# A change to a kernel

A Trainium2 kernel in Tile for eight cores. Each change is traced through the code before it is run; then its result is given, and at the end why.

## The inputs

From the reference program:

~~~python
D_MODEL = 1024
BATCH = 1
SEQ = 256
DEPTH = 2
CHUNK = 64
N_MIXERS = 2
N_ATTN_LAYERS = (DEPTH + 1) // 2
N_HGRN_LAYERS = DEPTH // 2
A_HEADS = 8
A_HEAD_DIM = D_MODEL // (2 * A_HEADS)
A_QK_WIDTH = A_HEADS * 2 * A_HEAD_DIM
A_V_WIDTH = A_HEADS * 2 * A_HEAD_DIM
Q_BLOCK = 128
ROT_DIM = A_HEAD_DIM // 4
ROPE_THETA = 500000.0
H_EXPAND = 128
H_HEADS = D_MODEL // H_EXPAND
H_WIDTH = H_HEADS * H_EXPAND
H_VDIM = H_WIDTH // H_HEADS
N_EXPERTS = 64
N_GROUPS = 8
TOPK_GROUP = 4
TOP_K = 8
EXPERT_FF = D_MODEL // 4
ROUTED_SCALE = 2.5
MOE_BLOCK = 256
ALPHA = (2 * DEPTH) ** 0.25
BETA = (8 * DEPTH) ** -0.25
LN_EPS = 1e-5
kernel_name = "hybrid_diffattn_hgrn2_moe_deepnorm"
~~~

The reference program's inputs, by name, type and shape, before any split over the cores:

~~~text
x: bfloat16 [1, 256, 1024]
attn_w_in: bfloat16 [1, 1024, 3072]
attn_w_out: bfloat16 [1, 1024, 1024]
attn_lambda: bfloat16 [1, 4, 64]
attn_subln: bfloat16 [1, 128]
hgrn_w_in: bfloat16 [1, 1024, 4096]
hgrn_w_out: bfloat16 [1, 1024, 1024]
hgrn_lower_bounds: bfloat16 [2, 1024]
hgrn_norm: bfloat16 [1, 128]
moe_router: bfloat16 [2, 1024, 64]
moe_router_bias: bfloat16 [2, 64]
moe_w_gate_up: bfloat16 [2, 64, 1024, 512]
moe_w_down: bfloat16 [2, 64, 256, 1024]
shared_w_gate_up: bfloat16 [2, 1024, 512]
shared_w_down: bfloat16 [2, 256, 1024]
ln_gain: bfloat16 [2, 2, 1024]
ln_bias: bfloat16 [2, 2, 1024]
~~~

## The kernel

This version passes the check below. Parts that the changes do not touch are left out, as marked.

~~~python
import math
import numpy as np
import ml_dtypes
import concourse.bass as bass
from concourse import mybir
BF = mybir.dt.bfloat16
H16 = mybir.dt.float16
F32 = mybir.dt.float32
ALU = mybir.AluOpType
AF = mybir.ActivationFunctionType
AXL = mybir.AxisListType
AX = ("core_a", "core_b", "hbm")
GROUPS = [list(range(8))]
S, D, CH = 256, 1024, 64
CAP = 64
ALPHA = 4.0 ** 0.25
LN_EPS = 1e-5
LAM_INIT = 0.8 - 0.6 * math.exp(0.0)
NLEV = 8
def input_shard_spec():
    return {
        "attn_w_out": (None, AX, None),
        "hgrn_w_out": (None, AX, None),
        "hgrn_lower_bounds": (None, AX),
        "moe_w_gate_up": (None, AX, None, None),
        "moe_w_down": (None, AX, None, None),
    }
def _bf(a):
    return np.ascontiguousarray(a, dtype=np.float32).astype(ml_dtypes.bfloat16)
def _consts():
# ... lines 31 to 33 left out
    R = np.zeros((128, 128), np.float32)
# ... lines 35 to 66 left out
    c["iota"] = _bf(np.tile(np.arange(1, CAP + 1, dtype=np.float32), (128, 1)))
    a0 = np.zeros((128, NLEV, 128), np.float32)
    a1 = np.zeros((128, NLEV, 128), np.float32)
    msk = np.zeros((128, NLEV, 128), np.float32)
# ... lines 71 to 73 left out
    a1[:, 0, :] = s_ <= t_
    for L in range(1, NLEV):
        h = 128 >> L
        blk_s, blk_t = s_ // (2 * h), t_ // (2 * h)
        ref = blk_t * 2 * h + h - 1
        up = t_ > ref
        aa = np.where(up, (s_ > ref) & (s_ <= t_), (s_ > t_) & (s_ <= ref))
        a0[:, L, :] = aa
        a1[:, L, :] = aa
        msk[:, L - 1, :] = (blk_s == blk_t) & (s_ <= ref) & (t_ > ref)
    msk[:, NLEV - 1, :] = np.eye(128)
    c["aL"] = _bf(np.concatenate([a0, a1[:, :1]], 1).reshape(128, -1))
    c["lmask"] = _bf(msk.reshape(128, -1))
    return c
PACK = ("mk", "ones", "sel", "lnm", "tri", "iota")
def kernel(tc, ins, outs):
    nc = tc.nc
    out = outs[0]
    V, A, P, T, SP = nc.vector, nc.scalar, nc.gpsimd, nc.tensor, nc.sync
    NW = 8
    SYNC = mybir.DependencyInfo(mybir.DependencyClass.Sync, mybir.DependencyReason.DATA)
    NOSYNC = mybir.DependencyInfo(mybir.DependencyClass.NoSync, mybir.DependencyReason.DATA)
    def after(insts, dep, info=SYNC):
        if dep is None:
            return
        for i in insts:
            tc.add_manual_dep(i.ins, dep.ins.name, info, reason="order")
    with tc.tile_pool(name="cst", bufs=1) as cst, tc.tile_pool(name="wk", bufs=1) as wk, \
            tc.tile_pool(name="wt", bufs=NW) as wt, \
            tc.tile_pool(name="ps", bufs=2, space=bass.MemoryType.PSUM) as ps:
        def psA(name):
            return ps.tile([128, 512], F32, name=name, tag="psA")
        def psB(name):
            return ps.tile([128, 512], F32, name=name, tag="psB")
        def psC(name):
            return ps.tile([128, 512], F32, name=name, tag="psC")
        def psD(name):
            return ps.tile([128, 512], F32, name=name, tag="psD")
        pid = SP.partition_id()
        C = {}
        cd = _consts()
        def pack(keys, nm, eng):
            arr = np.concatenate([cd[k] for k in keys], 1)
            h = nc.inline_tensor(np.ascontiguousarray(arr), name="c_" + nm)
            t = cst.tile(list(arr.shape), F32 if arr.dtype == np.float32 else BF, name="k_" + nm)
            i = eng.dma_start(out=t[:], in_=h[:])
            o = 0
            for k in keys:
                C[k] = t[:, o:o + cd[k].shape[1]]
                o += cd[k].shape[1]
            return i
        pack(("idb", "bj", "rotT"), "id", SP)
        xn = wk.tile([128, 2, 1024], BF, name="xn", tag="got")
        lnp = wk.tile([4, 8, 256], BF, name="lnp", tag="agb", bufs=2)
        A.dma_start(out=lnp[:, 0:4, :], in_=ins["ln_gain"].rearrange("l i (j c) -> j (l i) c", j=4))
        A.dma_start(out=lnp[:, 4:8, :], in_=ins["ln_bias"].rearrange("l i (j c) -> j (l i) c", j=4))
        wqkv = wk.tile([128, 8, 3, 128], BF, name="wqkv", tag="win")
        def load_qkv(j):
            SP.dma_start(out=wqkv[:, :, j, :],
                         in_=ins["attn_w_in"][0, :, bass.ds(pid * 128 + j * 1024, 128)].rearrange("(k p) n -> p k n", p=128))
        SP.dma_start(out=xn[:, 0], in_=ins["x"][0, 0:128, :])
        SP.dma_start(out=xn[:, 1], in_=ins["x"][0, 128:256, :])
        lamp = wk.tile([128, 256], BF, name="lamp")
        SP.dma_start(out=lamp[:], in_=ins["attn_lambda"][0].flatten().unsqueeze(0).to_broadcast([128, 256]))
        subg = wk.tile([128, 1], BF, name="subg")
# ... lines 139 to 144 left out
        wrb = wk.tile([128, 2, 8, 64], BF, name="wrb")
# ... lines 146 to 149 left out
        def wslot(key):
            if key not in wex:
                wex[key] = (wt.tile([128, 8, 512], BF, name="wgu", tag="wgu"), wt.tile([128, 2, 1024], BF, name="wdn", tag="wdn"))
            return wex[key]
        def expert_piece(l, u, w):
            if u < 36:
                e, j = divmod(u, 6)
            else:
                e, j = (6 + (u - 36) // 4, (u - 36) % 4) if u < 44 else (6 + (u - 44) // 2, 4 + (u - 44) % 2)
            gu, dn = wslot((l, e))
            if j < 4:
                return SP.dma_start(out=gu[:, 2 * j:2 * (j + w), :],
                                    in_=ins["moe_w_gate_up"][l, e, 256 * j:256 * (j + w), :].rearrange("(k p) n -> p k n", p=128))
            return SP.dma_start(out=dn[:, j - 4:j - 4 + w, :],
                                in_=ins["moe_w_down"][l, e, 128 * (j - 4):128 * (j - 4 + w), :].rearrange("(k p) n -> p k n", p=128))
        def stream(l, n, gate=None):
            n = min(n, 48 - pieces[l])
            while n > 0:
                w = 2 if n > 1 and pieces[l] % 2 == 0 else 1
                i = expert_piece(l, pieces[l], w)
                pieces[l] += w
                n -= w
                after([i], gate)
        def load_shared_full(l, js, gate=None):
            gu, dn = wslot((l, "s"))
            r = [SP.dma_start(out=gu[:, 4 * j:4 * j + 4, :], in_=ins["shared_w_gate_up"][l, 512 * j:512 * j + 512, :]
                              .rearrange("(k p) n -> p k n", p=128)) if j < 2 else
                 SP.dma_start(out=dn[:], in_=ins["shared_w_down"][l].rearrange("(k p) n -> p k n", p=128)) for j in js]
            after(r, gate)
        def load_shared(l, gate=None):
            gu = wk.tile([128, 8, 2, 32], BF, name="wsgu", tag="wsgu")
            dn = wk.tile([32, 1024], BF, name="wsd", tag="wsd")
            r = []
            for j in range(2):
                r.append(SP.dma_start(out=gu[:, :, j, :], in_=ins["shared_w_gate_up"][l, :, bass.ds(pid * 32 + 256 * j, 32)]
                                      .rearrange("(k p) n -> p k n", p=128)))
            r.append(SP.dma_start(out=dn[:], in_=ins["shared_w_down"][l, bass.ds(pid * 32, 32), :]))
            wsh[l] = (gu, dn)
            after(r, gate)
        def load_hgrn_cols(whin, js, gate):
            r = []
            for j in js:
                r.append(SP.dma_start(out=whin[:, :, j, :],
                                      in_=ins["hgrn_w_in"][0, :, bass.ds(pid * 128 + j * 1024, 128)].rearrange("(k p) n -> p k n", p=128)))
            after(r, gate)
        wout_a = wk.tile([128, 1024], BF, name="wout_a", tag="wout")
# ... lines 196 to 199 left out
        rbias = wk.tile([32, 2, 64], BF, name="rbias")
        SP.dma_start(out=rbias[:], in_=ins["moe_router_bias"][:, :].unsqueeze(0).to_broadcast([32, 2, 64]))
        xo = wk.tile([128, 256], BF, name="xo")
# ... lines 203 to 205 left out
        lbn = wk.tile([128, 2, 128], BF, name="lbn")
        SP.dma_start(out=lbn[:], in_=ins["hgrn_lower_bounds"][:, :].unsqueeze(0).to_broadcast([128, 2, 128]))
        ng = wk.tile([128, 1], BF, name="ng")
# ... lines 209 to 212 left out
        mhalf = cst.tile([128, 1], F32, name="mhalf")
        V.memset(mhalf[:], -0.5)
        zer = cst.tile([128, 512], BF, name="zer")
        V.memset(zer[:], 0.0)
        def warm(n, first=None, width=512):
            pw = psC("pw")
            for i in range(n):
                m = T.matmul(pw[:, 0:width], lhsT=zer[:, 0:128], rhs=zer[:, 0:width], start=True, stop=True)
                if i == 0:
                    after([m], first, NOSYNC)
            return m
        idh = cst.tile([128, 128], H16, name="idh")
        idf = cst.tile([128, 128], F32, name="idf")
        V.tensor_copy(idh[:], C["idb"])
        lnm = cst.tile([128, 128], F32, name="lnm")
        P.tensor_copy(idf[:], C["idb"])
        lng = wk.tile([128, 8, 256], BF, name="lng")
        wg = cst.tile([128, 2, 2, 8, 64], H16, name="wg")
        bWm = cst.tile([32, 2, 2, 64], F32, name="bWm")
        toks = cst.tile([1, 16], F32, name="toks")
        rb2 = cst.tile([32, 2, 64], F32, name="rb2")
        hN = cst.tile([128, 128], F32, name="hN")
        cN = cst.tile([128, 128], F32, name="cN")
        lcol = cst.tile([128, 5, 2, 4], F32, name="lcol")
        def prep_rows(rows, first):
            for i in rows:
                pb = psD("pb")
                m = T.matmul(pb[:], lhsT=C["bj"][0:4, :], rhs=lnp[:, 2 * i:2 * i + 2, :], start=True, stop=True)
                after([m], first, NOSYNC)
                if i % 2 == 0:
                    A.copy(lng[:, 2 * i:2 * i + 2, :], pb[:].rearrange("p (a c) -> p a c", a=2))
                else:
                    V.tensor_copy(lng[:, 2 * i:2 * i + 2, :], pb[:].rearrange("p (a c) -> p a c", a=2))
        def prep_cols(first):
            for n, r in enumerate((0, 4, 2, 6, 5)):
                ptb = ps.tile([128, 256], BF, name="ptbb", tag="psB")
                for c in range(2):
                    m = T.transpose(ptb[:, c * 128:(c + 1) * 128], lng[:, r, c * 128:(c + 1) * 128], C["idb"])
                    after([m], first, NOSYNC)
                A.copy(lcol[:, n], ptb[:].rearrange("p (c j t) -> p c j t", c=2, j=4)[:, :, :, 0])
        def prep_router(l, first=None):
            w32 = wk.tile([128, 4, 2, 64], F32, name="w32", tag="sm0")
            i0 = P.tensor_tensor(w32[:], wrb[:, l].rearrange("p (j c) n -> p j c n", c=2),
                            lcol[:, 2 * l].rearrange("p c j -> p j c").unsqueeze(3).to_broadcast([128, 4, 2, 64]), op=ALU.mult)
            w3 = w32[:].rearrange("p j c n -> p (j c) n")
            after([i0], first, NOSYNC)
            P.tensor_copy(wg[:, l, 0], w3)
            P.tensor_tensor(wg[:, l, 1], w3, wg[:, l, 0], op=ALU.subtract)
        def prep_bias(l, first):
            if True:
                for i in range(2):
                    bc = wk.tile([128, 2, 4, 32], BF, name="bc", tag="bc", bufs=2)
                    i_bc = A.copy(bc[:], lcol[:, 2 * l + i].unsqueeze(3).to_broadcast([128, 2, 4, 32]))
                    plb = psD("plb")
                    for k in range(8):
                        m = T.matmul(plb[0:32, 0:64], lhsT=bc[:, k % 2, k // 2, :], rhs=wrb[:, l, k, :], start=k == 0, stop=k == 7)
                        if k == 0:
                            after([m], first, NOSYNC)
                            after([i_bc], first, NOSYNC)
                    A.copy(bWm[:, l, i], plb[0:32, 0:64])
        def prep_lb(first):
            after([P.tensor_tensor(hN[:], lbn[:, 1], lbn[:, 0], op=ALU.subtract)], first, NOSYNC)
            A.activation(hN[:], hN[:], AF.Tanh, scale=0.5)
            P.tensor_scalar(cN[:], hN[:], 0.25, 0.75, op0=ALU.mult, op1=ALU.add)
            P.tensor_scalar(hN[:], hN[:], -0.25, 0.25, op0=ALU.mult, op1=ALU.add)
        def mix_partial(oT, sq, wout, tag):
            oTv = oT[:].rearrange("p b s a -> p b (s a)")
            sqv = sq[:].rearrange("p b s a -> p b (s a)")
            pss = psD("pss")
            for b in range(2):
                T.matmul(pss[:, b:b + 1], lhsT=sqv[:, b], rhs=C["ones"][:, 0:1], start=True, stop=True)
            ms = wk.tile([128, 2], F32, name="ms" + tag)
            V.tensor_scalar(ms[:], pss[:, 0:2], 1.0 / 128, LN_EPS, op0=ALU.mult, op1=ALU.add)
            rs = wk.tile([128, 2], F32, name="rs" + tag)
            P.tensor_tensor(rs[:], ms[:], mhalf[:].to_broadcast([128, 2]), op=ALU.pow)
            part = wk.tile([128, 2, 1024], H16, name="part" + tag, tag="part")
            for h in range(2):
                for b in range(2):
                    pp = psA("pp") if b == 0 else psB("pp2")
                    m_pp = T.matmul(pp[:], lhsT=oTv[:, b], rhs=wout[:, h * 512:(h + 1) * 512], start=True, stop=True)
                    dst = part[:, b, h * 512:(h + 1) * 512]
                    if b == 0:
                        m_evac[0] = A.mul(dst, pp[:], rs[:, b:b + 1])
                    else:
                        V.tensor_scalar(dst, pp[:], rs[:, b:b + 1], None, op0=ALU.mult)
            return part, m_pp
        ntok = [0]
        m_evac = [None]
        m_last = [None]
        def token():
            i = ntok[0]
            ntok[0] += 1
            return tc.keep_in_program_order(P.memset(toks[0:1, i:i + 1], 0.0))
        def exchange_partial(part, tag):
            got = wk.tile([128, 2, 1024], H16, name="got" + tag, tag="got")
            with tc.collective(replica_groups=GROUPS, shared_outs=[got[:]], sems=1) as cc:
                (r,) = cc.sems
                n = 0
                for h in range(2):
                    n += cc.remote_dma_broadcast_einops(
                        got[:, :, h * 512:(h + 1) * 512], part[:, :, h * 512:(h + 1) * 512], remote_sem=r,
                        rearrange="R (S a) b c -> S (R a) b c")
                tok = token()
                cc.wait_inc(r, n, acquire=[got[:]])
            return got, tok
        res = [None]
        def reduce_ln(got, xres, li, tag, l=None, xt=None, scale=ALPHA):
# ... lines 320 to 324 left out
            z = wk.tile([128, 256], F32, name="z" + tag, tag="z")
            st = wk.tile([128, 2], F32, name="st" + tag)
            V.scalar_tensor_tensor(z[:], xres[:], scale, pz[:, 0:256], op0=ALU.mult, op1=ALU.add, accum_out=st[:, 0:1])
            junk = wk.tile([128, 256], F32, name="junk", tag="junk")
# ... lines 329 to 336 left out
            if l is not None:
                zT = wk.tile([128, 2, 2, 4, 32], H16, name="zT" + tag, tag="xT32")
# ... lines 339 to 348 left out
            mv = wk.tile([128, 4], F32, name="mv" + tag)
# ... lines 350 to 353 left out
            if l is not None:
                after([i_lo], m_var, NOSYNC)
                V.tensor_scalar(mv[:, 3:4], mv[:, 0:1], -1.0, None, op0=ALU.mult)
                lg = wk.tile([32, 64], F32, name="lg" + tag, tag="t_lg")
                V.scalar_tensor_tensor(lg[:], bWm[:, l, 0], mv[0:32, 3:4], plg[0:32, 0:64], op0=ALU.mult, op1=ALU.add)
                m_lg = V.scalar_tensor_tensor(lg[:], lg[:], mv[0:32, 2:3], bWm[:, l, 1], op0=ALU.mult, op1=ALU.add)
            if xt is not None:
                zh = wk.tile([128, 256], H16, name="zh" + tag, tag="x1b")
                i_zh = V.scalar_tensor_tensor(zh[:], z[:], mv[:, 0:1], lng[:, li, :], op0=ALU.subtract, op1=ALU.mult)
                after([i_zh], m_var, NOSYNC)
                dgr = wk.tile([128, 128], H16, name="dgr" + tag, tag="dgr")
# ... lines 365 to 373 left out
            if li == 3:
                x1 = wk.tile([128, 256], BF, name="x1" + tag, tag="x1b")
            else:
                x1 = wk.tile([128, 256], F32, name="x1" + tag, tag="x1", bufs=2)
# ... lines 378 to 383 left out
        ENG = [mybir.EngineType.PE, mybir.EngineType.Activation, mybir.EngineType.DVE, mybir.EngineType.SP, mybir.EngineType.Pool]
        OV = CAP
        def overflow(l, pcs, cnt, pm, gat16, xg):
            N2 = S - OV
            reg = nc.values_load(cnt[0:1, 8:9], engines=ENG, min_val=0, max_val=S)
            with tc.If(reg > OV):
                with tc.For_i(0, 8, 1) as e:
                    re_ = nc.values_load(cnt[0:1, bass.ds(e, 1)], engines=ENG, min_val=0, max_val=S)
                    with tc.If(re_ > OV):
                        gu = []
                        for k2 in range(4):
                            g = wk.tile([128, 2, 512], BF, name="ogu", tag="ye" if k2 < 3 else "sm0", bufs=4 if k2 < 3 else 1)
# ... lines 396 to 398 left out
                        dn = wk.tile([128, 2, 1024], BF, name="odn", tag="xTa")
                        SP.dma_start(out=dn[:], in_=ins["moe_w_down"][l, bass.ds(e, 1)].rearrange("o (k p) n -> p (o k) n", p=128))
                        pe2 = wk.tile([128, 2, 4], F32, name="pe2", tag="pe2")
                        V.tensor_copy(pe2[:, :, 0:1], gat16[:, :, bass.ds(e, 1)])
                        V.tensor_copy(pe2[:, :, 1:2], pm[:, :, bass.ds(e, 1)])
                        Pt = wk.tile([128, 1024], H16, name="oP", tag="Pm")
# ... lines 405 to 413 left out
                        for kp in range(4):
                            if kp % 2 == 0:
                                xet = wk.tile([128, 1024], H16, name="oxe", tag="xe", bufs=2)
# ... lines 417 to 433 left out
                        sg = wk.tile([128, 512], F32, name="osg", tag="sm1")
                        A.activation(sg[:, 0:2 * N2], pgu[0][:, 0:2 * N2], AF.Silu)
                        hp = wk.tile([128, 1024], H16, name="ohp", tag="Pg")
                        V.tensor_tensor(hp[:, 512:512 + 2 * N2], sg[:, 0:2 * N2], pgu[1][:, 0:2 * N2], op=ALU.mult)
                        hh = hp[:, 512:512 + 2 * N2].rearrange("p (f s) -> p f s", f=2)
                        yo = [wk.tile([128, 1024], H16, name="yo", tag="xe", bufs=2) for _ in range(2)]
                        mt = ((0, 128), (128, N2 - 128))
                        for i, (o, m) in enumerate(mt):
                            ptb = ps.tile([128, 256], H16, name="ptb", tag="psB")
# ... lines 443 to 455 left out
        def moe(l, lg, x1, hooks):
            tag = "m%d" % l
            x1b = wk.tile([128, 256], H16, name="x1b" + tag, tag="x1b")
            A.copy(x1b[:], x1[:])
            xg = wk.tile([128, 2, 1024], H16, name="xg" + tag, tag="agb", bufs=2)
            gat = wk.tile([128, 2, 8], F32, name="gat" + tag, tag="t_gat")
            gsum = wk.tile([128, 2, 1], F32, name="gsum" + tag, tag="t_gsum")
            gts = wk.tile([32, 64], F32, name="gts" + tag, tag="t_gts")
            with tc.collective(replica_groups=GROUPS, shared_outs=[xg[:], gat[:], gsum[:]], sems=3) as cc:
# ... lines 465 to 472 left out
                th = wk.tile([32, 64], F32, name="th" + tag, tag="t_th")
                A.activation(th[:], lg[:], AF.Tanh, scale=0.5)
                ch = wk.tile([32, 64], F32, name="ch" + tag, tag="t_ch")
                V.scalar_tensor_tensor(ch[:], th[:], 0.5, rb2[:, l], op0=ALU.mult, op1=ALU.add)
                sc = wk.tile([32, 64], F32, name="sc" + tag, tag="t_sc")
                A.activation(sc[:], th[:], AF.Copy, scale=0.5, bias=0.5)
                g8 = wk.tile([32, 8, 8], F32, name="g8" + tag, tag="t_g8")
                for g in range(8):
                    V.max(g8[:, g, :], ch[:, g * 8:(g + 1) * 8])
                gs = wk.tile([32, 8], F32, name="gs" + tag)
                V.tensor_tensor(gs[:], g8[:, :, 0], g8[:, :, 1], op=ALU.add)
                gm = wk.tile([32, 8], F32, name="gm" + tag)
# ... lines 485 to 489 left out
                ws = wk.tile([32, 1], F32, name="ws" + tag)
# ... lines 491 to 498 left out
            if l == 1:
                sgu, sdn = wex[(l, "s")]
                xoT = wk.tile([128, 2, 4, 32], H16, name="xoT", tag="xT32")
                pxo = ps.tile([128, 256], H16, name="pxo", tag="psC")
# ... lines 503 to 513 left out
                shg = wk.tile([128, 64], F32, name="shg1", tag="t_shg")
                A.activation(shg[:], psg[:, 0:64], AF.Silu)
                hso = wk.tile([128, 2, 32], H16, name="hso", tag="t_hshn")
# ... lines 517 to 525 left out
                xs = wk.tile([128, 256], F32, name="xs")
                i_xs = V.scalar_tensor_tensor(xs[:], x1[:], ALPHA, psy[:, 0:256], op0=ALU.mult, op1=ALU.add)
                res[0] = xs
            if l == 0:
                wsgu, wsd = wsh[l]
                xTa = wk.tile([128, 2, 8, 128], H16, name="xTa" + tag, tag="xTa")
                psh = psB("psh")
                for b in range(2):
                    ptx1 = ps.tile([128, 8, 128], H16, name="ptx1", tag="psC" if b == 0 else "psD")
# ... lines 535 to 544 left out
            mb = wk.tile([128, 2, 8], BF, name="mb" + tag)
# ... lines 546 to 549 left out
            pm = wk.tile([128, 2, 8], H16, name="pm" + tag)
# ... lines 551 to 554 left out
            cnt = wk.tile([1, 10], mybir.dt.int32, name="cnt" + tag, tag="t_cnt")
            i_cnt = V.tensor_copy(cnt[:, 0:8], ppos[0:1, 16:24])
            V.reduce_max(cnt[:, 8:9], cnt[:, 0:8], axis=AXL.X)
            gn = wk.tile([128, 2], F32, name="gn" + tag)
            gat16 = wk.tile([128, 2, 8], H16, name="gat16" + tag)
            Pm = wk.tile([128, 2, 8, CAP], H16, name="Pm" + tag, tag="Pm")
            Pg = wk.tile([128, 2, 8, CAP], H16, name="Pg" + tag, tag="Pg")
            def onehot(q):
                for b in range(2):
                    m_oh[0] = V.tensor_tensor(Pm[:, b, 2 * q:2 * q + 2, :], iota16[:].unsqueeze(1).to_broadcast([128, 2, CAP]),
                                    pm[:, b, 2 * q:2 * q + 2].unsqueeze(2).to_broadcast([128, 2, CAP]), op=ALU.is_equal)
            def gated(q):
                for b in range(2):
                    P.tensor_tensor(Pg[:, b, 2 * q:2 * q + 2, :], Pm[:, b, 2 * q:2 * q + 2, :],
                                    gat16[:, b, 2 * q:2 * q + 2].unsqueeze(2).to_broadcast([128, 2, CAP]), op=ALU.mult)
# ... lines 570 to 579 left out
            if l == 0:
                pshv = psh[:, 0:128].rearrange("p (b f n) -> p b f n", b=2, f=2)
                shg = wk.tile([128, 2, 32], F32, name="shg" + tag, tag="t_shg")
                A.activation(shg[:], pshv[:, :, 0], AF.Silu)
                hshn = wk.tile([128, 2, 32], H16, name="hshn" + tag, tag="t_hshn")
                hsh = wk.tile([32, 256], H16, name="hsh" + tag, tag="t_hsh")
            def finish_shared():
                after([V.tensor_tensor(hshn[:], shg[:], pshv[:, :, 1], op=ALU.mult)], m_oh[0], NOSYNC)
                pth = ps.tile([128, 256], H16, name="pth", tag="psD")
                for b in range(2):
                    T.transpose(pth[0:32, b * 128:(b + 1) * 128], hshn[:, b], idh[:])
                V.tensor_copy(hsh[:], pth[0:32, :])
            ys = []
            pcs = {}
            PgT = wk.tile([128, 4, 256], H16, name="PgT" + tag, tag="PgT")
            for q in range(4):
                xe = wk.tile([128, 8, 128], H16, name="xe", tag="xe", bufs=2)
# ... lines 597 to 615 left out
                def up(i):
                    gu, _ = wslot((l, 2 * q + i))
                    for f in range(4):
                        for k in range(8):
                            T.matmul(pgv[:, f, i, :], lhsT=gu[:, k, f * 128:(f + 1) * 128], rhs=xe[:, k, i * 64:(i + 1) * 64],
                                     start=k == 0, stop=k == 7)
                def gates_T():
                    gated(q)
                    ptb = ps.tile([128, 256], H16, name="ptb", tag="psD")
                    for b in range(2):
                        T.transpose(ptb[:, b * 128:(b + 1) * 128], Pg[:, b, 2 * q:2 * q + 2, :].rearrange("p e c -> p (e c)"), idh[:])
                    V.tensor_copy(PgT[:, q, :], ptb[:])
                def combine(h, b):
                    pc = psA("pc") if b == 0 else psD("pc2")
                    pcs[(h, b)] = pc
                    if l == 0:
                        T.matmul(pc[:], lhsT=hsh[:, b * 128:(b + 1) * 128], rhs=wsd[:, h * 512:(h + 1) * 512], start=True, stop=False)
                    for q2 in range(3):
                        T.matmul(pc[:], lhsT=PgT[:, q2, b * 128:(b + 1) * 128], rhs=ys[q2][:, h * 512:(h + 1) * 512],
                                 start=l == 1 and q2 == 0, stop=False)
# ... lines 636 to 641 left out
                sg = wk.tile([128, 256], F32, name="sg", tag="sg", bufs=2)
                A.activation(sg[:], pgu[:, 0:256], AF.Silu)
                hh = wk.tile([128, 2, 2, 64], H16, name="hh", tag="hh", bufs=2)
# ... lines 645 to 647 left out
                ye = wk.tile([128, 1024], H16, name="ye", tag="ye", bufs=4)
                ys.append(ye)
                if q < 3:
                    yT = wk.tile([128, 8, 128], H16, name="yT", tag="yT")
# ... lines 652 to 665 left out
                    pyt = ps.tile([128, 8, 128], H16, name="pyt", tag="psD")
# ... lines 667 to 671 left out
                for h in range(2):
# ... lines 673 to 678 left out
                    if h == 0:
                        A.copy(ye[:, 0:512], py[:])
                    else:
                        V.tensor_copy(ye[:, 512:1024], py[:])
            part = wk.tile([128, 2, 1024], H16, name="part" + tag, tag="part")
            got = wk.tile([128, 2, 1024], H16, name="got" + tag, tag="got")
            with tc.collective(replica_groups=GROUPS, shared_outs=[got[:]], sems=1) as cc:
# ... lines 686 to 688 left out
                for h in range(2):
                    for b in range(2):
                        pc = pcs[(h, b)]
                        m_last[0] = T.matmul(pc[:], lhsT=PgT[:, 3, b * 128:(b + 1) * 128], rhs=ys[3][:, h * 512:(h + 1) * 512],
                                             start=False, stop=True)
                        dst = part[:, b, h * 512:(h + 1) * 512]
                        if b == 0:
                            A.copy(dst, pc[:])
                        else:
                            V.tensor_copy(dst, pc[:])
                    n += cc.remote_dma_broadcast_einops(
                        got[:, :, h * 512:(h + 1) * 512], part[:, :, h * 512:(h + 1) * 512], remote_sem=r,
# ... lines 701 to 703 left out
            return got
        m_w = warm(6)
        prep_rows((0, 1), m_w)
        xT = wk.tile([128, 8, 256], BF, name="xT", tag="agb", bufs=2)
        for b in range(2):
            for g in range(2):
                ptx = ps.tile([128, 4, 128], BF, name="ptx", tag="psA" if g == 0 else "psB")
# ... lines 711 to 719 left out
        lt = wk.tile([128, 2, 64], F32, name="lt")
        lpv = lamp[:].rearrange("p (a b d) -> p a b d", a=2, b=2)
        V.tensor_tensor(lt[:], lpv[:, :, 0], lpv[:, :, 1], op=ALU.mult)
        ls = wk.tile([128, 4], F32, name="ls")
# ... lines 724 to 728 left out
        g8 = wk.tile([128, 1], F32, name="g8s")
        V.tensor_scalar(g8[:], subg[:], 1.0 - LAM_INIT, None, op0=ALU.mult)
        pqk = psC("pqk")
        qkb = wk.tile([128, 512], H16, name="qkb")
        t1 = wk.tile([128, 512], F32, name="t1", tag="sm0")
        t2 = wk.tile([128, 512], F32, name="t2", tag="sm1")
        qk = wk.tile([128, 512], H16, name="qk")
# ... lines 736 to 745 left out
        vv = wk.tile([128, 2, 128], H16, name="vv", tag="u_vv")
# ... lines 747 to 752 left out
        iota16 = cst.tile([128, CAP], H16, name="iota16")
# ... lines 754 to 756 left out
        aT = wk.tile([128, 2, 256], H16, name="aT")
        V.memset(aT[:, 1, 0:128], 0.0)
        scale = 64 ** -0.5
        last_exp = None
        for qt in (1, 0):
            nk = 128 * (qt + 1)
            mx = wk.tile([128, 2], F32, name="mx", tag="mx", bufs=2)
            sm = wk.tile([128, 4], F32, name="sm", tag="sm", bufs=2)
# ... lines 765 to 773 left out
            nm = wk.tile([128, 2], F32, name="nm", tag="nm", bufs=2)
            V.tensor_scalar(nm[:], mx[:], -scale, None, op0=ALU.mult)
            for m in range(2):
                pex = wk.tile([128, 256], H16, name="pex%d" % m, tag="pex", bufs=4)
# ... lines 778 to 785 left out
            dg = wk.tile([128, 2, 128], H16, name="dg", tag="dg", bufs=2)
# ... lines 787 to 797 left out
        oT = wk.tile([128, 2, 8, 16], H16, name="oT", tag="u_oT")
        pov = po[:, 0:256].rearrange("p (s b a) -> p b s a", b=2, a=16)
        sq = wk.tile([128, 2, 8, 16], H16, name="sq", tag="u_sq")
# ... lines 801 to 804 left out
        prep_bias(0, m_pp)
        ld = A.preload_act_table_set("silu_and_others")
        after([ld], m_evac[0], NOSYNC)
        warm(5, m_pp)
        got, tok = exchange_partial(part, "a")
        stream(0, 7, tok)
        lg, x1 = reduce_ln(got, xo, 0, "a", 0)
        whin = wk.tile([128, 8, 4, 128], BF, name="whin", tag="win")
        def gates0(t):
            stream(0, 48, t)
            load_hgrn_cols(whin, (1, 0), t)
            prep_router(1, t)
            prep_lb(t)
        hg = {}
        def sent0(t):
            prep_bias(1, m_last[0])
            hg["wout"] = wk.tile([128, 1024], BF, name="wout_h", tag="wout")
            load_hgrn_cols(whin, (2, 3), t)
            after([pack(("aL", "lmask"), "hg", SP)], t)
        got = moe(0, lg, x1, dict(xg=lambda t: None, gates=gates0, sent=sent0))
        x2s = wk.tile([128, 8, 32], H16, name="x2s")
        _, x2 = reduce_ln(got, x1, 1, "b", None, x2s)
        x2T = wk.tile([128, 8, 8, 32], H16, name="x2T", tag="agb", bufs=2)
# ... lines 828 to 833 left out
        after([SP.dma_start(out=hg["wout"][:], in_=ins["hgrn_w_out"][0])], tok)
# ... lines 835 to 837 left out
        logf = wk.tile([128, 2, 128], H16, name="logf")
        vh = wk.tile([128, 2, 128], H16, name="vh", tag="u_vv")
        pfn = psA("pfn")
        for b in range(2):
            for k in range(8):
                j, c = k // 2, k % 2
                T.matmul(pfn[:, b * 128:(b + 1) * 128], lhsT=xv[:, c * 4 + j, b * 128:(b + 1) * 128], rhs=whin[:, k, 1, :],
                         start=k == 0, stop=k == 7)
        ef = wk.tile([128, 2, 128], F32, name="ef", tag="f1k", bufs=3)
        A.activation(ef[:], pfn[:, 0:256].rearrange("p (b d) -> p b d", b=2), AF.Tanh, scale=0.5)
        for b in range(2):
            V.tensor_tensor(ef[:, b], ef[:, b], hN[:], op=ALU.mult)
            V.tensor_tensor(ef[:, b], ef[:, b], cN[:], op=ALU.add)
        pT = {}
        for nm_, jj, pl in (("q", 0, psC), ("g", 3, psD)):
            pp = pl("p" + nm_ + "T")
            for k in range(8):
                j, c = k // 2, k % 2
                T.matmul(pp[:, 0:256], lhsT=whin[:, k, jj, :], rhs=xv[:, c * 4 + j, :], start=k == 0, stop=k == 7)
            pT[nm_] = pp
        qT = wk.tile([128, 256], H16, name="qT")
        m_q = A.activation(qT[:], pT["q"][:, 0:256], AF.Silu)
        ld = A.preload_act_table_set("natural_log_exp_and_others")
        after([ld], m_q, NOSYNC)
        for b in range(2):
            m_ln = A.activation(logf[:, b], ef[:, b], AF.Ln)
            after([m_ln], ld, NOSYNC)
        kn = wk.tile([128, 2, 128], H16, name="kn")
        V.tensor_scalar(kn[:], ef[:], -1.0, 1.0, op0=ALU.mult, op1=ALU.add)
        pkt = ps.tile([128, 256], H16, name="pkt", tag="psB")
        for b in range(2):
            T.transpose(pkt[:, b * 128:(b + 1) * 128], kn[:, b], idh[:])
        kT = wk.tile([128, 256], H16, name="kT")
        V.tensor_copy(kT[:], pkt[:])
        pvn = psA("pvn")
        for b in range(2):
            for k in range(8):
                j, c = k // 2, k % 2
                T.matmul(pvn[:, b * 128:(b + 1) * 128], lhsT=xv[:, c * 4 + j, b * 128:(b + 1) * 128], rhs=whin[:, k, 2, :],
                         start=k == 0, stop=k == 7)
        V.tensor_copy(vh[:], pvn[:, 0:256].rearrange("p (b d) -> p b d", b=2))
        E_, Q_, K_, Sm = [], [], [], []
        m_e = None
        for b in range(2):
            eb = wk.tile([128, NLEV, 128], H16, name="E%d" % b, tag="ye", bufs=4)
            for h in range(2):
                pd = psB("pd") if h == 0 else psC("pd2")
                T.matmul(pd[:], lhsT=logf[:, b, :], rhs=C["aL"][:, b * 128 + h * 512:b * 128 + (h + 1) * 512], start=True, stop=True)
                m_e = A.activation(eb[:, 4 * h:4 * h + 4, :], pd[:].rearrange("p (l t) -> p l t", l=4), AF.Exp)
            E_.append(eb)
        ld = A.preload_act_table_set("silu_and_others")
        after([ld], m_e, NOSYNC)
        gT = wk.tile([128, 256], F32, name="gT", tag="f1k", bufs=3)
        m_g = A.activation(gT[:], pT["g"][:, 0:256], AF.Silu)
        after([m_g], ld, NOSYNC)
        for b in range(2):
            eb = E_[b]
            qb = wk.tile([128, NLEV, 128], H16, name="Q%d" % b, tag="xe", bufs=2)
            kb = wk.tile([128, NLEV, 128], H16, name="K%d" % b, tag="ye", bufs=4)
            for h in range(2):
                for dst, src in ((kb, kT), (qb, qT)):
                    eng = P if (b == 1 and h == 1 and dst is kb) else V
                    eng.tensor_tensor(dst[:, 4 * h:4 * h + 4], eb[:, 4 * h:4 * h + 4],
                                      src[:, b * 128:(b + 1) * 128].unsqueeze(1).to_broadcast([128, 4, 128]), op=ALU.mult)
            Q_.append(qb)
            K_.append(kb)
            sb_ = wk.tile([128, NLEV, 128], H16, name="Sm%d" % b, tag="sm%d" % b)
            for h in range(2):
                pss2 = psA("pss2") if h == 0 else psB("pss3")
                for i in range(4):
                    L = 4 * h + i
                    if L < NLEV - 1:
                        lk, rq = kb[:, L + 1 - b, :], qb[:, L + 1 - b, :]
                    else:
                        lk, rq = kT[:, b * 128:(b + 1) * 128], qT[:, b * 128:(b + 1) * 128]
                    T.matmul(pss2[:, i * 128:(i + 1) * 128], lhsT=lk, rhs=rq, start=True, stop=True)
                V.tensor_tensor(sb_[:, 4 * h:4 * h + 4, :], pss2[:].rearrange("p (l t) -> p l t", l=4),
                                C["lmask"].rearrange("p (l t) -> p l t", l=NLEV)[:, 4 * h:4 * h + 4, :], op=ALU.mult)
            Sm.append(sb_)
        pcx = psC("pcx")
        T.matmul(pcx[:, 0:128], lhsT=K_[0][:, 0, :], rhs=Q_[1][:, NLEV - 1, :], start=True, stop=True)
        Scx = wk.tile([128, 128], H16, name="Scx")
        A.copy(Scx[:], pcx[:, 0:128])
        V.tensor_scalar(gT[:], gT[:], ng[:], None, op0=ALU.mult)
        pho = psD("pho")
        for b in range(2):
            for L in range(NLEV):
                T.matmul(pho[:, b * 128:(b + 1) * 128], lhsT=vh[:, b, :], rhs=Sm[b][:, L, :], start=L == 0,
                         stop=(L == NLEV - 1 and b == 0))
            if b == 1:
                T.matmul(pho[:, 128:256], lhsT=vh[:, 0, :], rhs=Scx[:], start=False, stop=True)
        oTh = wk.tile([128, 2, 8, 16], H16, name="oTh", tag="u_oT")
        phv = pho[:, 0:256].rearrange("p (s b a) -> p b s a", b=2, a=16)
        sqh = wk.tile([128, 2, 8, 16], H16, name="sqh", tag="u_sq")
        A.activation(sqh[:], phv, AF.Square)
        V.tensor_tensor(oTh[:], phv, gT[:].rearrange("p (s b a) -> p b s a", b=2, a=16), op=ALU.mult)
        part, m_pp = mix_partial(oTh, sqh, wout_h, "h")
        warm(5, m_pp)
        got, tok = exchange_partial(part, "c")
        stream(1, 6, tok)
        lg, x3 = reduce_ln(got, x2, 2, "c", 1)
        got = moe(1, lg, x3, dict(xg=lambda t: None, gates=lambda t: stream(1, 48, t), sent=lambda t: None))
        _, x4 = reduce_ln(got, res[0], 3, "d", scale=1.0)
        fin = [wk.tile([64, 8, 256], BF, name="fin%d" % h, tag="agb", bufs=2) for h in range(2)]
        ov = out[0].rearrange("(r t) (j c) -> j t r c", r=8, j=4)
# ... lines 943 to 951 left out
~~~

## The check

Each version is built for the chip and then run in the instruction-level simulator with its race detector on. The run must end, and the outputs must be finite and agree with the reference within bounds. A version can fail by a data race, a semaphore race, a deadlock, NaN or inf, wrong values, a read of memory that it has not written, or a refusal by the build. The simulator fills memory that was never written with NaN and refuses most reads of bytes that still belong to an earlier tile. Tile gives a tile its slot at its first write; tiles of one tag take their slots in the order in which the code first writes them, while other ready work may be reordered; a deadlock over slots is found when the kernel is built. The race detector takes semaphore waits and drains, with what follows from them, as order. Queue order serves between TensorE's matmuls and transposes, except in the row-tile case below; on another engine it does not order a compute instruction's write after an earlier compute instruction's read, whatever the distance. It also counts as data races, when nothing orders them, two engines on one PSUM bank and 32-partition quadrant, reads included; two matmuls from different row tiles of one tiling mode into one bank and quadrant; and two Pool instructions in which different Q7 cores both read or both write the same 16 partitions, the cores being counted from each operand's start partition. A wait on an engine's compute instruction covers its earlier compute instructions. Most reads of SBUF or PSUM bytes last written under another tensor's name are refused, padding included.

## Change 1, to the kernel above

~~~diff
--- before.py
+++ after.py
@@ -83,7 +83,11 @@
         msk[:, L - 1, :] = (blk_s == blk_t) & (s_ <= ref) & (t_ > ref)
     msk[:, NLEV - 1, :] = np.eye(128)
     c["aL"] = _bf(np.concatenate([a0, a1[:, :1]], 1).reshape(128, -1))
-    c["lmask"] = _bf(msk.reshape(128, -1))
+    low = np.zeros((128, 6, 32), np.float32)
+    for i in range(6):
+        for q in range(4):
+            low[32 * q:32 * q + 32, i] = msk[32 * q:32 * q + 32, 2 + i, 32 * q:32 * q + 32]
+    c["lmask"] = _bf(low.reshape(128, -1))
     return c
 PACK = ("mk", "ones", "sel", "lnm", "tri", "iota")
 def kernel(tc, ins, outs):
@@ -231,8 +235,7 @@
         bWm = cst.tile([32, 2, 2, 64], F32, name="bWm")
         toks = cst.tile([1, 16], F32, name="toks")
         rb2 = cst.tile([32, 2, 64], F32, name="rb2")
-        hN = cst.tile([128, 128], F32, name="hN")
-        cN = cst.tile([128, 128], F32, name="cN")
+        lbt = cst.tile([128, 128], F32, name="lbt")
         lcol = cst.tile([128, 5, 2, 4], F32, name="lcol")
         def prep_rows(rows, first):
             for i in rows:
@@ -271,10 +274,9 @@
                             after([i_bc], first, NOSYNC)
                     A.copy(bWm[:, l, i], plb[0:32, 0:64])
         def prep_lb(first):
-            after([P.tensor_tensor(hN[:], lbn[:, 1], lbn[:, 0], op=ALU.subtract)], first, NOSYNC)
-            A.activation(hN[:], hN[:], AF.Tanh, scale=0.5)
-            P.tensor_scalar(cN[:], hN[:], 0.25, 0.75, op0=ALU.mult, op1=ALU.add)
-            P.tensor_scalar(hN[:], hN[:], -0.25, 0.25, op0=ALU.mult, op1=ALU.add)
+            after([P.tensor_tensor(lbt[:], lbn[:, 1], lbn[:, 0], op=ALU.subtract)], first, NOSYNC)
+            A.activation(lbt[:], lbt[:], AF.Tanh, scale=0.5)
+            P.tensor_scalar(lbt[:], lbt[:], 0.5, 0.5, op0=ALU.mult, op1=ALU.add)
         def mix_partial(oT, sq, wout, tag):
             oTv = oT[:].rearrange("p b s a -> p b (s a)")
             sqv = sq[:].rearrange("p b s a -> p b (s a)")
@@ -693,7 +695,7 @@
                                              start=False, stop=True)
                         dst = part[:, b, h * 512:(h + 1) * 512]
                         if b == 0:
-                            A.copy(dst, pc[:])
+                            m_evac[0] = A.copy(dst, pc[:])
                         else:
                             V.tensor_copy(dst, pc[:])
                     n += cc.remote_dma_broadcast_einops(
@@ -817,6 +819,8 @@
             prep_lb(t)
         hg = {}
         def sent0(t):
+            ld = A.preload_act_table_set("natural_log_exp_and_others")
+            after([ld], m_evac[0], NOSYNC)
             prep_bias(1, m_last[0])
             hg["wout"] = wk.tile([128, 1024], BF, name="wout_h", tag="wout")
             load_hgrn_cols(whin, (2, 3), t)
@@ -844,10 +848,13 @@
                 T.matmul(pfn[:, b * 128:(b + 1) * 128], lhsT=xv[:, c * 4 + j, b * 128:(b + 1) * 128], rhs=whin[:, k, 1, :],
                          start=k == 0, stop=k == 7)
         ef = wk.tile([128, 2, 128], F32, name="ef", tag="f1k", bufs=3)
-        A.activation(ef[:], pfn[:, 0:256].rearrange("p (b d) -> p b d", b=2), AF.Tanh, scale=0.5)
-        for b in range(2):
-            V.tensor_tensor(ef[:, b], ef[:, b], hN[:], op=ALU.mult)
-            V.tensor_tensor(ef[:, b], ef[:, b], cN[:], op=ALU.add)
+        ee = wk.tile([128, 2, 128], F32, name="ee", tag="f1k", bufs=3)
+        den = wk.tile([128, 2, 128], F32, name="den", tag="f1k", bufs=3)
+        A.activation(ee[:], pfn[:, 0:256].rearrange("p (b d) -> p b d", b=2), AF.Exp, scale=-1.0)
+        V.tensor_scalar(den[:], ee[:], 1e30, 1.0, op0=ALU.min, op1=ALU.add)
+        V.scalar_tensor_tensor(ee[:], ee[:], 1e30, lbt[:].unsqueeze(1).to_broadcast([128, 2, 128]), op0=ALU.min, op1=ALU.mult)
+        V.reciprocal(den[:], den[:])
+        V.scalar_tensor_tensor(ef[:], ee[:], 1.0, den[:], op0=ALU.add, op1=ALU.mult)
         pT = {}
         for nm_, jj, pl in (("q", 0, psC), ("g", 3, psD)):
             pp = pl("p" + nm_ + "T")
@@ -856,12 +863,13 @@
                 T.matmul(pp[:, 0:256], lhsT=whin[:, k, jj, :], rhs=xv[:, c * 4 + j, :], start=k == 0, stop=k == 7)
             pT[nm_] = pp
         qT = wk.tile([128, 256], H16, name="qT")
-        m_q = A.activation(qT[:], pT["q"][:, 0:256], AF.Silu)
-        ld = A.preload_act_table_set("natural_log_exp_and_others")
-        after([ld], m_q, NOSYNC)
         for b in range(2):
             m_ln = A.activation(logf[:, b], ef[:, b], AF.Ln)
-            after([m_ln], ld, NOSYNC)
+        eq = wk.tile([128, 256], F32, name="eq", tag="sm1")
+        eg = wk.tile([128, 256], F32, name="eg", tag="t_eg")
+        A.activation(eq[:], pT["q"][:, 0:256], AF.Exp, scale=-1.0)
+        V.tensor_scalar(eq[:], eq[:], 1.0, None, op0=ALU.add)
+        A.activation(eg[:], pT["g"][:, 0:256], AF.Exp, scale=-1.0)
         kn = wk.tile([128, 2, 128], H16, name="kn")
         V.tensor_scalar(kn[:], ef[:], -1.0, 1.0, op0=ALU.mult, op1=ALU.add)
         pkt = ps.tile([128, 256], H16, name="pkt", tag="psB")
@@ -876,54 +884,80 @@
                 T.matmul(pvn[:, b * 128:(b + 1) * 128], lhsT=xv[:, c * 4 + j, b * 128:(b + 1) * 128], rhs=whin[:, k, 2, :],
                          start=k == 0, stop=k == 7)
         V.tensor_copy(vh[:], pvn[:, 0:256].rearrange("p (b d) -> p b d", b=2))
+        V.reciprocal(eq[:], eq[:])
+        V.tensor_tensor(qT[:], pT["q"][:, 0:256], eq[:], op=ALU.mult)
+        gT = wk.tile([128, 256], F32, name="gT", tag="f1k", bufs=3)
+        P.tensor_scalar(eg[:], eg[:], 1.0, None, op0=ALU.add)
+        V.reciprocal(eg[:], eg[:])
+        V.scalar_tensor_tensor(gT[:], pT["g"][:, 0:256], ng[:], eg[:], op0=ALU.mult, op1=ALU.mult)
         E_, Q_, K_, Sm = [], [], [], []
         m_e = None
         for b in range(2):
             eb = wk.tile([128, NLEV, 128], H16, name="E%d" % b, tag="ye", bufs=4)
             for h in range(2):
                 pd = psB("pd") if h == 0 else psC("pd2")
-                T.matmul(pd[:], lhsT=logf[:, b, :], rhs=C["aL"][:, b * 128 + h * 512:b * 128 + (h + 1) * 512], start=True, stop=True)
+                m_pd = T.matmul(pd[:], lhsT=logf[:, b, :], rhs=C["aL"][:, b * 128 + h * 512:b * 128 + (h + 1) * 512], start=True, stop=True)
                 m_e = A.activation(eb[:, 4 * h:4 * h + 4, :], pd[:].rearrange("p (l t) -> p l t", l=4), AF.Exp)
             E_.append(eb)
         ld = A.preload_act_table_set("silu_and_others")
         after([ld], m_e, NOSYNC)
-        gT = wk.tile([128, 256], F32, name="gT", tag="f1k", bufs=3)
-        m_g = A.activation(gT[:], pT["g"][:, 0:256], AF.Silu)
-        after([m_g], ld, NOSYNC)
+        m_sc = warm(2, m_pd)
         for b in range(2):
             eb = E_[b]
             qb = wk.tile([128, NLEV, 128], H16, name="Q%d" % b, tag="xe", bufs=2)
             kb = wk.tile([128, NLEV, 128], H16, name="K%d" % b, tag="ye", bufs=4)
             for h in range(2):
                 for dst, src in ((kb, kT), (qb, qT)):
+                    lo, hi = 4 * h, 4 * h + 4
+                    if dst is qb and b == 0 and h == 0:
+                        lo = 1
+                    if dst is kb and b == 1 and h == 1:
+                        hi = NLEV - 1
                     eng = P if (b == 1 and h == 1 and dst is kb) else V
-                    eng.tensor_tensor(dst[:, 4 * h:4 * h + 4], eb[:, 4 * h:4 * h + 4],
-                                      src[:, b * 128:(b + 1) * 128].unsqueeze(1).to_broadcast([128, 4, 128]), op=ALU.mult)
+                    eng.tensor_tensor(dst[:, lo:hi], eb[:, lo:hi],
+                                      src[:, b * 128:(b + 1) * 128].unsqueeze(1).to_broadcast([128, hi - lo, 128]), op=ALU.mult)
             Q_.append(qb)
             K_.append(kb)
-            sb_ = wk.tile([128, NLEV, 128], H16, name="Sm%d" % b, tag="sm%d" % b)
-            for h in range(2):
-                pss2 = psA("pss2") if h == 0 else psB("pss3")
-                for i in range(4):
-                    L = 4 * h + i
-                    if L < NLEV - 1:
-                        lk, rq = kb[:, L + 1 - b, :], qb[:, L + 1 - b, :]
+            psc = psA("psc") if b == 0 else psB("psc1")
+            w = 1 - b
+            T.matmul(psc[0:64, 0:64], lhsT=kb[:, w, 0:64], rhs=qb[:, w, 64:128], start=True, stop=True)
+            T.matmul(psc[:, 64:128], lhsT=kb[:, w + 1, :], rhs=qb[:, w + 1].rearrange("p (n h t) -> p n h t", n=2, h=2)[:, :, 1],
+                     start=True, stop=True)
+            for i in range(6):
+                for k in range(4):
+                    tt = slice(32 * k, 32 * k + 32)
+                    if i < 5:
+                        lk, rq = kb[:, w + 2 + i, tt], qb[:, w + 2 + i, tt]
                     else:
-                        lk, rq = kT[:, b * 128:(b + 1) * 128], qT[:, b * 128:(b + 1) * 128]
-                    T.matmul(pss2[:, i * 128:(i + 1) * 128], lhsT=lk, rhs=rq, start=True, stop=True)
-                V.tensor_tensor(sb_[:, 4 * h:4 * h + 4, :], pss2[:].rearrange("p (l t) -> p l t", l=4),
-                                C["lmask"].rearrange("p (l t) -> p l t", l=NLEV)[:, 4 * h:4 * h + 4, :], op=ALU.mult)
-            Sm.append(sb_)
+                        tb = slice(b * 128 + 32 * k, b * 128 + 32 * k + 32)
+                        lk, rq = kT[:, tb], qT[:, tb]
+                    m_sc = T.matmul(psc[tt, 128 + 32 * i:160 + 32 * i], lhsT=lk, rhs=rq, start=True, stop=True)
+            warm(2, m_sc)
+            sb_ = wk.tile([128, 8, 32], H16, name="Sm%d" % b, tag="sm%d" % b)
+            s64 = wk.tile([64, 64], H16, name="s64%d" % b)
+            V.tensor_tensor(sb_[:, 0:6].rearrange("p l t -> p (l t)"), psc[:, 128:320], C["lmask"], op=ALU.mult)
+            A.copy(s64[:], psc[0:64, 0:64])
+            A.copy(sb_[0:32, 6], psc[0:32, 64:96])
+            A.copy(sb_[64:96, 6], psc[64:96, 96:128])
+            Sm.append((sb_, s64))
         pcx = psC("pcx")
         T.matmul(pcx[:, 0:128], lhsT=K_[0][:, 0, :], rhs=Q_[1][:, NLEV - 1, :], start=True, stop=True)
         Scx = wk.tile([128, 128], H16, name="Scx")
         A.copy(Scx[:], pcx[:, 0:128])
-        V.tensor_scalar(gT[:], gT[:], ng[:], None, op0=ALU.mult)
+        ld = A.preload_act_table_set("silu_and_others")
+        after([ld], m_e, NOSYNC)
         pho = psD("pho")
         for b in range(2):
-            for L in range(NLEV):
-                T.matmul(pho[:, b * 128:(b + 1) * 128], lhsT=vh[:, b, :], rhs=Sm[b][:, L, :], start=L == 0,
-                         stop=(L == NLEV - 1 and b == 0))
+            sb_, s64 = Sm[b]
+            o = b * 128
+            for k in range(4):
+                tt = slice(32 * k, 32 * k + 32)
+                for i in range(6):
+                    T.matmul(pho[:, o + 32 * k:o + 32 * k + 32], lhsT=vh[tt, b, :], rhs=sb_[tt, i, :], start=i == 0,
+                             stop=i == 5 and k == 0 and b == 0)
+            T.matmul(pho[:, o + 32:o + 64], lhsT=vh[0:32, b, :], rhs=sb_[0:32, 6, :], start=False, stop=b == 0)
+            T.matmul(pho[:, o + 64:o + 128], lhsT=vh[0:64, b, :], rhs=s64[:], start=False, stop=False)
+            T.matmul(pho[:, o + 96:o + 128], lhsT=vh[64:96, b, :], rhs=sb_[64:96, 6, :], start=False, stop=b == 0)
             if b == 1:
                 T.matmul(pho[:, 128:256], lhsT=vh[:, 0, :], rhs=Scx[:], start=False, stop=True)
         oTh = wk.tile([128, 2, 8, 16], H16, name="oTh", tag="u_oT")
~~~

### Trace

1. Hunks in diff order.
- `lmask`: six 32x32 diagonal sets, `[128, 192]` instead of `[128, 1024]`.
- `hN`, `cN` become `lbt`; `prep_lb` builds it.
- `m_evac[0]` is also set in `moe`; `sent0` preloads an activation set after it.
- Forget gate: `ee`, `den`, `ef` on tag `f1k` (3 slots), using Exp and a reciprocal.
- q and g gates: Exp into `eq` (tag `sm1`) and `eg` (tag `t_eg`), then reciprocals; `gT` is made earlier with `ng` folded in.
- `warm` calls on `psC`.
- `qb`, `kb`: one level skipped in each of two cases.
- Scores: one bank `psc` (psA or psB) per b, in blocks; `sb_` becomes `[128, 8, 32]`, `s64` is new.
- `pho`: products over 32-row and 64-row slices of `vh`, in column pieces of one psD bank.

2. `lmask` and its consumer. `low[..., i]` takes `msk` index 2+i, level h=16 for i=0 down to h=1 for i=4, then the identity for i=5. The consumer is `psc[:, 128:320]`, 192 columns, against 6*32=192. Are all 192 columns written on all partitions? `psc[tt, 128 + 32 * i:160 + 32 * i]` runs k=0..3 and i=0..5: first [0:32, 128:160], a middle trip i=3, k=2 gives [64:96, 224:256], last [96:128, 288:320]. The area is full. The multiply takes one PSUM input and one SBUF input, which VectorE allows. Closed. The constant shrinks by 1664 bytes per partition and `cN` goes away, against 1 KiB for `eg` and small `s64` tiles, so no space sum is needed.

3. Gate algebra. The old form was f = (0.25-0.25T)*tanh(x/2) + 0.75+0.25T. With lb = 0.5+0.5T that is lb+(1-lb)*sigmoid(x). The new form is (1+lb*e)/(1+e), e=exp(-x): `ee` becomes min(e,1e30)*lb, `den` is 1/(1+min(e,1e30)), and `ef` is (ee+1)*den. These are equal. `den` reads `ee` before the in-place update, on one engine and with Tile tracking the reuse. `lbt` is written in `prep_lb` in `gates0`, before use. Closed.

4. Tag `f1k`: the first writes are `ee`, `den`, `ef`, then `gT`. The fourth takes the slot of `ee`, whose last reader is the write of `ef`, which does not depend on `gT`. No cycle. `eq` on `sm1` is last read by `qT`, well before `Sm1` is written into that tag. `pT["g"]` is released by `gT` before `pho` needs psD. Closed.

5. Operand legality of `gT`: in0 is PSUM, `eg` is SBUF, `ng` is a per-partition scalar. The `P.tensor_scalar` on `eg` touches SBUF only. Closed.

6. Skipped levels. For b=0, `qb` level 0 is unwritten; w=1, so reads are levels 1, 2 and 3..7. For b=1, `kb` level 7 is unwritten; w=0, so reads are levels 0, 1 and 2..6. `pcx` reads `K_[0][:, 0, :]`, written (b=0, h=0, full for kb), and `Q_[1][:, 7, :]`, written (hi=8 for qb). Closed by `hi - lo` and these ranges.

7. Scores on PE tiles. Are there different row tiles here? Each `lk` and `rq` spans all 128 partitions (`kb[:, ...]`, `kT[:, tb]`), so each contraction uses all rows; only the output partition, that is the column tile, moves. Every product is a single start/stop matmul, so cleared bits do no harm. The off-diagonal copies also match: `[:, :, 1]` selects t=32..63 and 96..127, so [0:32, 64:96] and [64:96, 96:128] are the two h=32 blocks. `sb_[32:64, 6]` is not written, and not read either. ACT copies and the VectorE multiply share the bank, but Tile serializes two engines on one bank. Closed.

8. `pho` on PE tiles. The lines are
`lhsT=vh[tt, b, :], rhs=sb_[tt, i, :]` into `pho[:, o + 32 * k:o + 32 * k + 32]`.
For b=0, k=0: rows 0:32, output all 128 partitions, columns 0:32. For k=1: rows 32:64, columns 32:64 of the same bank; k=2 uses rows 64:96; k=3 rows 96:128. The Trainium skill takes the row position from where the SBUF operands start, so these are four row tiles of one mode (32 rows by 128 columns), and each writes all four quadrants of one 2 KiB bank.

9. Does anything order k=0, i=5 before k=1, i=0? Both are TensorE instructions issued one after the other, with no `after` and no other engine between. Their inputs `vh` and `sb_` need waits only on earlier VectorE and ACT work. The Trainium skill's PSUM page says different row tiles may not access one bank at the same time and that software must synchronize them; disjoint columns do not help, since it speaks of bank and quadrant. Tile leaves two TensorE instructions to queue order, which the check accepts except across row tiles. So this pair is a PSUM data race on every schedule that keeps code order, and any reordering still leaves four row tiles in one bank. The old `pho` used `vh[:, b, :]`, all rows, and had no such pair.

10. Accumulation flags of the same block. `start=i == 0` occurs for each k. The Trainium skill says `first_mm` clears the bits of the whole bank on the quadrants written. After k=3 starts, the bits of columns 0:96 are clear and only 96:128 are set. Then `pho[:, o + 32:o + 64]` with `start=False` overwrites the k=1 sums, and `pho[:, o + 64:o + 128]` overwrites the k=2 sums in 64:96 while adding in 96:128. For b=1 the later `Scx` product, `start=False` over 128:256, overwrites 128:160 and adds elsewhere. The diagonal-block terms are lost, so the output on a chip is wrong too.

11. Remaining places. `sent0` preloads a set after `m_evac[0]`, which by then holds the ACT copy of the same exchange; the order edge points back. `prep_bias(1, ...)` uses only ACT copies. The `silu_and_others` preload appears twice, a cost only. The `warm` calls write their own psC tiles from full-row operands. All close. The moved lines sit between printed ones, so the parts left out do not decide these.

12. Ranking. Step 9 is certain, and is met when the race detector sees the `pho` products. On a chip step 10 would give wrong values. No build refusal or slot cycle was found. The forecast is a data race between row tiles in the `pho` bank, with wrong values on a chip behind it.

Verdict before the run: it fails with a data race (chance of passing: 3 in 100).

### Result

The version failed with a data race.

~~~text
concourse.bass_interp.WorkerRaceCondition: Worker process crashed during simulation: 1 (exit code 1), 2 (exit code 1), 3 (exit code 1), 4 (exit code 1), 5 (exit code 1), 6 (exit code 1), 7 (exit code 1), 8 (exit code 1)
Worker 1 raised bass_rust.PsumBankConflict: PSUM bank conflict (core 0): PE WRITE(pho_1698) and the earlier PE WRITE(pho_1698) both use PSUM bank 2, partitions 0-31, and nothing orders them: the earlier instruction is PE instruction #1630 and engine PE is only synchronized with PE instructions through #1594. PSUM collision: two Tensor Engine matmuls from different row tiles (stationary operands at SBUF partitions 0 and 32, tiling mode 32x128) write the same PSUM bank quadrant (partitions 0-127 and 0-127) without ordering. The PE array runs different row tiles of one tiling mode concurrently; o [cut]
Prior Instruction I-1704 :  PE Matmult out=[dt.float32@pho_1698_set:[[512, 128], [1, 32]]] in=[dt.float16@Sm0_1645_set+160:[[256, 32], [1, 32]], dt.float16@vh_1508_set:[[256, 32], [1, 128]]] start_tensor_calc=False stop_tensor_calc=True tile_size=(32, 128) tile_position=(0, 0) ldweights=False  layer=timed_kernel
Current Instruction I-1705 :  PE Matmult out=[dt.float32@pho_1698_set+32:[[512, 128], [1, 32]]] in=[dt.float16@Sm0_1645_set+8192:[[256, 32], [1, 32]], dt.float16@vh_1508_set+8192:[[256, 32], [1, 128]]] start_tensor_calc=True stop_tensor_calc=False tile_size=(32, 128) tile_position=(32, 0) ldweights=False  layer=timed_kernel
Prior Instruction Traceback:
File "kernel.py", line 956, in kernel
T.matmul(pho[:, o + 32 * k:o + 32 * k + 32], lhsT=vh[tt, b, :], rhs=sb_[tt, i, :], start=i == 0,
~~~

## Trying a fix

Step 9 found this race: I-1704 is k=0, i=5 and I-1705 is k=1, i=0, at tile positions (0, 0) and (32, 0). Step 10 found the lost sums. A repair needs full-row `pho` products; in this try `sb_` is block-diagonal with zeros elsewhere, with one `start` per b.

~~~diff
--- before.py
+++ after.py
@@ -934,11 +934,14 @@
                     m_sc = T.matmul(psc[tt, 128 + 32 * i:160 + 32 * i], lhsT=lk, rhs=rq, start=True, stop=True)
             warm(2, m_sc)
-            sb_ = wk.tile([128, 8, 32], H16, name="Sm%d" % b, tag="sm%d" % b)
-            s64 = wk.tile([64, 64], H16, name="s64%d" % b)
-            V.tensor_tensor(sb_[:, 0:6].rearrange("p l t -> p (l t)"), psc[:, 128:320], C["lmask"], op=ALU.mult)
-            A.copy(s64[:], psc[0:64, 0:64])
-            A.copy(sb_[0:32, 6], psc[0:32, 64:96])
-            A.copy(sb_[64:96, 6], psc[64:96, 96:128])
-            Sm.append((sb_, s64))
+            sb_ = wk.tile([128, 6, 128], H16, name="Sm%d" % b, tag="sm%d" % b)
+            V.memset(sb_[:], 0.0)
+            for k in range(4):
+                tt = slice(32 * k, 32 * k + 32)
+                V.tensor_tensor(sb_[tt, :, 32 * k:32 * k + 32], psc[tt, 128:320].rearrange("p (l t) -> p l t", l=6),
+                                C["lmask"].rearrange("p (l t) -> p l t", l=6)[tt, :, :], op=ALU.mult)
+            A.copy(sb_[0:64, 0, 64:128], psc[0:64, 0:64])
+            A.copy(sb_[0:32, 0, 32:64], psc[0:32, 64:96])
+            A.copy(sb_[64:96, 0, 96:128], psc[64:96, 96:128])
+            Sm.append(sb_)
         pcx = psC("pcx")
         T.matmul(pcx[:, 0:128], lhsT=K_[0][:, 0, :], rhs=Q_[1][:, NLEV - 1, :], start=True, stop=True)
@@ -949,14 +952,7 @@
         pho = psD("pho")
         for b in range(2):
-            sb_, s64 = Sm[b]
-            o = b * 128
-            for k in range(4):
-                tt = slice(32 * k, 32 * k + 32)
-                for i in range(6):
-                    T.matmul(pho[:, o + 32 * k:o + 32 * k + 32], lhsT=vh[tt, b, :], rhs=sb_[tt, i, :], start=i == 0,
-                             stop=i == 5 and k == 0 and b == 0)
-            T.matmul(pho[:, o + 32:o + 64], lhsT=vh[0:32, b, :], rhs=sb_[0:32, 6, :], start=False, stop=b == 0)
-            T.matmul(pho[:, o + 64:o + 128], lhsT=vh[0:64, b, :], rhs=s64[:], start=False, stop=False)
-            T.matmul(pho[:, o + 96:o + 128], lhsT=vh[64:96, b, :], rhs=sb_[64:96, 6, :], start=False, stop=b == 0)
+            for i in range(6):
+                T.matmul(pho[:, b * 128:(b + 1) * 128], lhsT=vh[:, b, :], rhs=Sm[b][:, i, :], start=i == 0,
+                         stop=i == 5 and b == 0)
             if b == 1:
                 T.matmul(pho[:, 128:256], lhsT=vh[:, 0, :], rhs=Scx[:], start=False, stop=True)
~~~

All `pho` products now contract 128 rows, so no two row tiles meet in its bank, and each b has one `start`; b=0 is complete before b=1 clears the bits. The three off-diagonal blocks lie outside the diagonal squares of plane 0. `sb_` takes 1536 bytes per partition, below the 2048 that tags `sm0` and `sm1` already hold. The remaining risk is a hidden fault in the gates, the table preloads or the left-out lines. Chance of passing: 86 in 100.

The patched version passed the check.

The run confirms the build, the race detector and the output bounds for the whole version; it was not run on a chip. The patch cures both faults by full-row `pho` products over a zero-padded `sb_` and one `start` per b. It gives up the 32-row and 64-row slices, and uses one memset and four masked multiplies per b in place of one multiply. The try's sentence that a repair needs full-row `pho` products is too strict for the race: a wait between products of different row tiles, or a separate PSUM bank for each row tile, would also keep to the rule. No printed place shows the same slip.

## Why change 1 failed

The deciding rule is the Trainium skill's PSUM rule that different row tiles may not access one bank at the same time and that software must order them. The starting kernel was protected by `vh[:, b, :]`, which contracts all 128 rows.

A run on a chip would be harmed too: the PSUM page measured error 1004 for two row tiles from 4 fp32 columns per matmul, and here there are 32. That chip result is not run for this kernel.

The trace in hindsight. The forecast was right, and steps 8 and 9 decided it. Step 10 is overbroad at its end: "The diagonal-block terms are lost". By its own bit arithmetic they are lost in columns 32:96 and 128:224, and survive in 0:32, 96:128 and 224:256. The failing run stopped before its outputs were compared, so that second fault showed no values. The patched version lacks it: the one `start` for b=1 clears the bank's bits only after the b=0 sums are complete, and their data stay. Step 11 places the `sent0` preload after the exchange copy, although the call of that hook is left out, so its claim that the parts left out do not decide these is not supported there. The passing run agrees with the gate algebra of step 3, which the patch left as it was.

To carry over. When a matmul's contraction is cut to row slices to save work, check whether any two slices fall in different row tiles and write one PSUM bank and quadrant with nothing but queue order between them; also count how many `start=True` fall in that bank before later accumulating products.
